# A change to a kernel

A Trainium2 kernel in raw Bass. Each change is traced through the code before it is run; then its result is given, and at the end why.

## The inputs

From the reference program:

~~~python
D_MODEL = 1024
BATCH = 1
SEQ = 512
DEPTH = 1
HEAD_DIM = 64
SWA_Q_HEADS = 8
SWA_KV_HEADS = 2
SWA_WINDOW = 128
FOX_HEADS = 8
BLOCK = 128
ROPE_THETA = 10000.0
N_EXPERTS = 32
TOP_K = 4
D_FF_EXPERT = D_MODEL
SWIGLU_LIMIT = 7.0
SWIGLU_ALPHA = 1.702
EPS = 1e-6
NEG = -1e30
ATTN_SCALE = HEAD_DIM ** -0.5
SWA_Q_W = SWA_Q_HEADS * HEAD_DIM
SWA_KV_W = SWA_KV_HEADS * HEAD_DIM
FOX_W = FOX_HEADS * HEAD_DIM
IN_SPLITS = (SWA_Q_W, SWA_KV_W, SWA_KV_W, FOX_W, FOX_W, FOX_W, FOX_HEADS, 2 * D_MODEL)
IN_W = SWA_Q_W + 2 * SWA_KV_W + 3 * FOX_W + FOX_HEADS + 2 * D_MODEL
kernel_name = "hybrid_swa_sink_fox_moe_block"
_drawn_inputs = setup_inputs
def setup_inputs(seed: int = 0) -> dict:
    key = jax.random.key(seed)
    ks = jax.random.split(key, 24)
    f32 = jnp.float32
    def nrm(k, shape, scale):
        return jax.random.normal(k, shape, f32) * scale
    L = DEPTH
    return {
        "x": nrm(ks[0], (BATCH, SEQ, D_MODEL), 1.0),
        "positions": (jnp.arange(SEQ, dtype=jnp.int32)[None, :]
                      + jax.random.randint(ks[1], (BATCH, 1), 0, 4096, dtype=jnp.int32)),
        "norm1_g": 1.0 + nrm(ks[2], (L, D_MODEL), 0.02),
        "w_in": nrm(ks[3], (L, D_MODEL, IN_W), D_MODEL ** -0.5),
        "b_forget": 3.0 + nrm(ks[4], (L, FOX_HEADS), 0.5),
        "b_gate": nrm(ks[5], (L, 2 * D_MODEL), 0.02),
        "q_norm_swa": 1.0 + nrm(ks[6], (L, HEAD_DIM), 0.02),
        "k_norm_swa": 1.0 + nrm(ks[7], (L, HEAD_DIM), 0.02),
        "sinks": nrm(ks[8], (L, SWA_Q_HEADS), 0.5),
        "q_norm_fox": 1.0 + nrm(ks[9], (L, HEAD_DIM), 0.02),
        "k_norm_fox": 1.0 + nrm(ks[10], (L, HEAD_DIM), 0.02),
        "w_o_swa": nrm(ks[11], (L, SWA_Q_W, D_MODEL), SWA_Q_W ** -0.5),
        "w_o_fox": nrm(ks[12], (L, FOX_W, D_MODEL), FOX_W ** -0.5),
        "w_out": nrm(ks[13], (L, D_MODEL, D_MODEL), D_MODEL ** -0.5),
        "norm2_g": 1.0 + nrm(ks[14], (L, D_MODEL), 0.02),
        "w_router": nrm(ks[15], (L, D_MODEL, N_EXPERTS), D_MODEL ** -0.5),
        "b_router": nrm(ks[16], (L, N_EXPERTS), 0.01),
        "w_gate_up": nrm(ks[17], (L, N_EXPERTS, D_MODEL, 2 * D_FF_EXPERT), D_MODEL ** -0.5),
        "b_gate_up": nrm(ks[18], (L, N_EXPERTS, 2 * D_FF_EXPERT), 0.01),
        "w_down": nrm(ks[19], (L, N_EXPERTS, D_FF_EXPERT, D_MODEL), D_FF_EXPERT ** -0.5),
        "b_down": nrm(ks[20], (L, N_EXPERTS, D_MODEL), 0.01),
    }
def setup_inputs(seed=0):
    import zlib
    import numpy as np
    out = dict(_drawn_inputs(seed))
    spreads = {}
    factors = {'b_gate': 4.408,
     'q_norm_swa': 3.457,
     'k_norm_swa': 3.969,
     'sinks': 31.057,
     'k_norm_fox': 3.563,
     'b_gate_up': 8.0,
     'b_down': 8.0}
    for name, (base, spread) in spreads.items():
        noise = np.random.default_rng([zlib.crc32(name.encode()), seed]).standard_normal(out[name].shape)
        drawn = base * np.exp(spread * noise) if base else spread * noise
        out[name] = __import__('jax').numpy.asarray(drawn.astype(out[name].dtype))
    for name, factor in factors.items():
        out[name] = (out[name] * factor).astype(out[name].dtype)
    return out
~~~

## The kernel

This version passes the check below. Parts that the changes do not touch are left out, as marked.

~~~python
from contextlib import ExitStack
import numpy as np
import concourse.bass as bass
from concourse import mybir
F32 = mybir.dt.float32
F32R = mybir.dt.float32r
BF16 = mybir.dt.bfloat16
I32 = mybir.dt.int32
ALU = mybir.AluOpType
ACT = mybir.ActivationFunctionType
AX = mybir.AxisListType
P = 128
HD = 64
ROPE_THETA = 10000.0
TOP_K = 4
LIMIT = 7.0
ALPHA = 1.702
EPS = 1e-6
NEG = -1e30
SCALE = HD ** -0.5
GW = 256
SLOTS = 96
MAGIC = 12582912.0
TWO_PI = 2.0 * np.pi
# ... lines 25 to 27 left out
def bc(ap, axis, n):
    new = ap.unsqueeze(axis)
    shape = list(new.shape)
    shape[axis] = n
    return new.broadcast_to(shape)
def hybrid_block(nc, x, positions, norm1_g, w_in, b_forget, b_gate, q_norm_swa, k_norm_swa, sinks,
                 q_norm_fox, k_norm_fox, w_o_swa, w_o_fox, w_out, norm2_g, w_router, b_router,
                 w_gate_up, b_gate_up, w_down, b_down, out):
    T, D = x.shape[1:]
    NB, KD = T // P, D // P
    HF = b_forget.shape[1]
    HQ = sinks.shape[1]
    QW, FW = HQ * HD, HF * HD
    KV = (w_in.shape[2] - QW - 3 * FW - HF - 2 * D) // (2 * HD)
    KVW = KV * HD
    QKV = QW + 2 * KVW + 3 * FW
    E, F = w_gate_up.shape[1], w_down.shape[2]
    F2 = 2 * F
    assert (NB, KD, HQ, HF, KV, E, F, QKV) == (4, 8, 8, 8, 2, 32, 1024, 2304)
    KA, VA, QF = QW, QW + KVW, QW + 2 * KVW
    KF, VF = QF + FW, QF + 2 * FW
    FL, GATE = QKV, QKV + HF
    SWA_H, FOX_H = HQ + KV, 2 * HF
    N_QKV, N_GATE, N_O, N_OUT = QKV // GW, 2 * D // GW, D // GW, D // GW
    G_GATE, G_O = N_QKV, N_QKV + N_GATE
    G_OUT = G_O + N_O
    G_END = G_OUT + N_OUT
    MAX_EXTRA = T * TOP_K // SLOTS
    LEVELS = -(-T // SLOTS) - 1
    ITEMS = E + MAX_EXTRA + 1
    N_AT, LAST_AT = 63, 62
# ... lines 59 to 63 left out
    with ExitStack() as ctx:
# ... lines 65 to 67 left out
            def __init__(self, size):
                self.start, self.end = Region.top, Region.top + size
                self.at = self.start
                Region.top = self.end
                assert self.end <= nc.sbuf_usable_end, (self.end, nc.sbuf_usable_end)
            def rewind(self, offset=0):
                self.at = self.start + offset
            def put(self, name, shape, dt=F32):
                size = int(np.prod(shape[1:])) * (2 if dt == BF16 else 4)
                t = nc.alloc_sbuf_tensor_at(name, shape, dt, offset=self.at)
                self.at += (size + 31) // 32 * 32
                assert self.at <= self.end, (name, self.at - self.end)
                return t
        K = 1024
# ... lines 82 to 96 left out
        gu_head = hold.put("gu_head", [P, 6, F2])
# ... lines 98 to 111 left out
        x_tok = xreg.put("x_tok", [P, NB, D])
# ... lines 113 to 137 left out
        aT = r2.put("aT", [P, KD, SLOTS])
        r2.at -= KD * SLOTS * 4
        aT_l = r2.put("aT_l", [P, KD, SLOTS], F32R)
# ... lines 141 to 167 left out
        aT_h = work.put("aT_h", [P, KD, SLOTS], F32R)
# ... lines 169 to 171 left out
        HN = SWA_H + FOX_H
# ... lines 173 to 197 left out
        bf_bc = const.put("bf_bc", [P, HF])
        sink_bc = const.put("sink_bc", [P, HQ])
        sink8 = const.put("sink8", [P, HQ])
        brt = const.put("brt", [P, E])
        w_rt = const.put("w_rt", [P, KD, E])
        g_sw = const.put("g_sw", [P, 2, HD])
        g_fx = const.put("g_fx", [P, 2])
        pos_i = const.put("pos_i", [P, NB], I32)
# ... lines 206 to 225 left out
        items = r2.put("items", [1, 64], I32)
# ... lines 227 to 235 left out
        ps = ctx.enter_context(nc.psum_tensor("ps", [P, 8, 512], F32))
# ... lines 237 to 239 left out
        h2_dram = nc.dram_tensor("h2_dram", (T, D), F32, kind="Internal").ap()
        acc_dram = nc.dram_tensor("acc_dram", (T + SLOTS, D), F32, kind="Internal").ap()
        BIG = 8.0 * T
# ... lines 243 to 248 left out
        w_dn_v = w_down.rearrange("l e (j k p) n -> (l e) j p k n", p=P, k=2)
        def sem(name):
            return ctx.enter_context(nc.semaphore(name))
        x_in = [sem(f"x_in{c}") for c in range(NB)]
        rows_in, small_in, wfl_in = sem("rows_in"), sem("small_in"), sem("wfl_in")
        stage_in = [sem("stage_in0"), sem("stage_in1")]
        b_dn_in = sem("b_dn_in")
        gu_in = [sem(f"gu_in{k}") for k in range(KD)]
        dn_in = [sem(f"dn_in{j}") for j in range(4)]
        pool_step, dve_step = sem("pool_step"), sem("dve_step")
        consts, ident_done, squared = sem("consts"), sem("ident_done"), sem("squared")
        var_ready, rstd_ready, hn_ready = sem("var_ready"), sem("rstd_ready"), sem("hn_ready")
        hT_ps, hT_hi, hT_ready = sem("hT_ps"), sem("hT_hi"), sem("hT_ready")
        rows_ps, vcol_ready, bgu_ready = sem("rows_ps"), sem("vcol_ready"), sem("bgu_ready")
        split_hi, split_lo = sem("split_hi"), sem("split_lo")
        group_done, group_out = sem("group_done"), sem("group_out")
# ... lines 265 to 283 left out
        bdn_ps, bdn_out, acc_set = sem("bdn_ps"), sem("bdn_out"), sem("acc_set")
        items_ready, zero_ready = sem("items_ready"), sem("zero_ready")
        sel_ready, list_ps, idx_ready, xg_in = sem("sel_ready"), sem("list_ps"), sem("idx_ready"), sem("xg_in")
        xT_ps, xT_ready = sem("xT_ps"), sem("xT_ready")
        gu_used = [sem(f"gu_used{k}") for k in range(KD)]
        g_biased, gu_out, g_ready, u_ready = sem("g_biased"), sem("gu_out"), sem("g_ready"), sem("u_ready")
        sig_ready, gs_ready, a_whole = sem("sig_ready"), sem("gs_ready"), sem("a_whole")
        a_hi, a_ready = sem("a_hi"), sem("a_ready")
# ... lines 292 to 295 left out
        dn_used = [sem(f"dn_used{j}") for j in range(4)]
        idx_s_ready, added, turn = sem("idx_s_ready"), sem("added"), sem("turn")
        y_ready, y_free = sem("y_ready"), sem("y_free")
        out_done = sem("out_done")
        def gu_chunk(k):
            return gu_head[:, k, :] if k < 6 else gu_tail[:, k - 6, :]
        def split_columns(chunk):
            return chunk.rearrange("p (a b n) -> p a b n", a=2, b=2)[:, :, 1, :]
        def gu_low(k):
            return split_columns(gu_head_l[:, k, :] if k < 6 else gu_tail_l[:, k - 6, :])
        units = [(c, b, h) for c in range(NB) for b in (0, 1) for h in range(8)]
        NU = len(units)
        QKT = [(s, j) for s in range(4) for j in range((HQ // 2, KV, HF // 2, HF // 2)[s])]
        QKT_BANK = (4, 5, 2, 3)
        def width(n):
            c, fox, _ = units[n]
            return (c + 1) * P if fox else min(c + 1, 2) * P
        block = ctx.enter_context(nc.Block())
        @block.sync
        def _(sp):
            for c in range(NB):
                sp.dma_start(x_tok[:, c, :], x_v[:, c, :]).then_inc(x_in[c], 16)
            for g in range(G_END):
                if g >= 2:
                    sp.wait_ge(split_lo, g - 1)
                dst, s = st_w[:, g % 2], stage_in[g % 2]
                if g < G_O:
                    c0 = g * GW if g < G_GATE else GATE + (g - G_GATE) * GW
                    sp.dma_start(dst, w_in_v[:, :, c0:c0 + GW]).then_inc(s, 16)
                elif g < G_OUT:
                    c0 = (g - G_O) * GW
                    sp.dma_start(dst[:, 0:4], w_oa_v[:, :, c0:c0 + GW]).then_inc(s, 16)
                    sp.dma_start(dst[:, 4:8], w_ob_v[:, :, c0:c0 + GW]).then_inc(s, 16)
                else:
                    c0 = (g - G_OUT) * GW
                    sp.dma_start(dst, w_out_v[:, :, c0:c0 + GW]).then_inc(s, 16)
                if g == 0:
                    sp.dma_start(wfl[:, :, 0:HF], w_in_v[:, :, FL:FL + HF]).then_inc(wfl_in, 16)
            def load_gu(e, k):
                src = w_gu_v[e, k] if isinstance(e, int) else w_gu_v[bass.ds(e, 1), k].rearrange("a p n -> (a p) n")
                sp.dma_start(gu_chunk(k), src).then_inc(gu_in[k], 16)
            def load_dn(e, j):
                src = w_dn_v[e, j] if isinstance(e, int) else w_dn_v[bass.ds(e, 1), j].rearrange("a p k n -> (a p) k n")
                sp.dma_start(wdn[:, j, :, :], src).then_inc(dn_in[j], 16)
            sp.wait_ge(m_sum, KD)
            for k in range(6):
                load_gu(0, k)
            sp.wait_ge(split_lo, G_END)
            for k in range(6, KD):
                load_gu(0, k)
            sp.wait_ge(group_done, G_END)
            for j in range(4):
                load_dn(0, j)
            for c in range(NB):
                sp.dma_start(b_dn[c * E:(c + 1) * E, :], b_down[0]).then_inc(b_dn_in, 16)
            for c in range(NB):
                sp.wait_ge(h2_ready, c + 1)
                sp.dma_start(h2_dram[c * P:(c + 1) * P, :], h2n[:, c, :]).then_inc(h2_stored, 16)
            for k in range(KD):
                sp.wait_ge(gu_used[k], 1)
                load_gu(1, k)
            sp.wait_ge(items_ready, 1)
            last = sp.value_load(items[0:1, LAST_AT:LAST_AT + 1], min_val=E - 1, max_val=E + MAX_EXTRA - 1)
            with sp.Fori(1, last) as i:
                e1 = sp.value_load(items[0:1, bass.ds(i + 1, 1)], min_val=0, max_val=E - 1)
                e = sp.value_load(items[0:1, bass.ds(i, 1)], min_val=0, max_val=E - 1)
                for k in range(KD):
                    sp.wait_ge(gu_used[k], i + 1)
                    load_gu(e1, k)
                for j in range(4):
                    sp.wait_ge(dn_used[j], i)
                    load_dn(e, j)
            e = sp.value_load(items[0:1, bass.ds(last, 1)], min_val=0, max_val=E - 1)
            for j in range(4):
                sp.wait_ge(dn_used[j], last)
                load_dn(e, j)
            sp.wait_ge(y_free, last + 2)
            sp.dma_start(out[0], acc_dram[0:T, :]).then_inc(out_done, 16)
            sp.wait_ge(out_done, 16)
        @block.gpsimd
        def _(pool):
            steps = [0]
            def then(ins):
                steps[0] += 1
                ins.then_inc(pool_step, 1)
                pool.wait_ge(pool_step, steps[0])
# ... lines 382 to 423 left out
            def gather():
                g.indirect_dma_start(out=xg[:, :], out_offset=None, in_=h2_dram[:, :],
                                     in_offset=bass.IndirectOffsetOnAxis(ap=idx_g[:, :], axis=0)).then_inc(xg_in, 16)
            def add_rows(n, column):
                pool.wait_ge(consts, 1)
                pool.wait_ge(y_ready, n + 1)
                g.tensor_copy(idx_s[:, :], idx_all[:, column]).then_inc(idx_s_ready, 1)
                pool.wait_ge(acc_set, 32)
                pool.wait_ge(idx_s_ready, n)
                g.indirect_dma_start(out=acc_dram[:, :],
                                     out_offset=bass.IndirectOffsetOnAxis(ap=idx_s[:, :], axis=0),
                                     in_=ysb[:, :], in_offset=None, compute_op=ALU.add).then_inc(added, 16)
                pool.wait_ge(added, n * 16)
                pool.sem_inc(y_free, 1)
# ... lines 438 to 454 left out
        def _(act):
            sc = nc.scalar
            act.dma_start(vec_rows[0:8, :], norm1_g[0].rearrange("(r c) -> r c", c=P)).then_inc(rows_in, 16)
            act.dma_start(vec_rows[8:16, :], norm2_g[0].rearrange("(r c) -> r c", c=P)).then_inc(rows_in, 16)
            act.dma_start(vec_rows[16:32, :], b_gate[0].rearrange("(r c) -> r c", c=P)).then_inc(rows_in, 16)
            act.dma_start(bgu_rows[:, :], b_gate_up[0]).then_inc(rows_in, 16)
            act.dma_start(bf_bc[:, :], b_forget[0].partition_broadcast(P)).then_inc(small_in, 16)
            act.dma_start(sink_bc[:, :], sinks[0].partition_broadcast(P)).then_inc(small_in, 16)
            act.dma_start(brt[:, :], b_router[0].partition_broadcast(P)).then_inc(small_in, 16)
            act.dma_start(g_sw[:, 0, :], q_norm_swa[0].partition_broadcast(P)).then_inc(small_in, 16)
            act.dma_start(g_sw[:, 1, :], k_norm_swa[0].partition_broadcast(P)).then_inc(small_in, 16)
            act.dma_start(w_rt[:, :, :], w_router[0].rearrange("(k p) e -> p k e", p=P)).then_inc(small_in, 16)
            with nc.allow_non_contiguous_dma(reason="a few hundred words onto partitions"):
                act.dma_start(pos_i[:, :], positions[0].rearrange("(c p) -> p c", p=P)).then_inc(small_in, 16)
                for a, w in enumerate((q_norm_fox, k_norm_fox)):
                    for half in (0, 1):
                        act.dma_start(g_fx[half * HD:(half + 1) * HD, a:a + 1],
                                      w[0].rearrange("(d o) -> d o", o=1)).then_inc(small_in, 16)
            for c in range(NB):
                act.wait_ge(x_in[c], 16)
                sc.activation(hn_tok[:, c, :], x_tok[:, c, :], ACT.Square,
                              accum_out=ssq[:, 0, c:c + 1]).then_inc(squared, 1)
            def split_high(g):
                act.wait_ge(stage_in[g % 2], stage_waits[g])
                if g >= 2:
                    act.wait_ge(group_done, g - 1)
                sc.copy(st_h[:, g % 2], st_w[:, g % 2]).then_inc(split_hi, 1)
# ... lines 482 to 552 left out
            def keep_odd(k):
                act.wait_ge(h2T_ps, k + 1)
                sc.activation(h2T[:, k, :], ps[:, 5, :], ACT.Identity,
                              scale=vcol[:, 8 + k:9 + k]).then_inc(h2T_out[1], 1)
# ... lines 557 to 575 left out
            def sigmoid(i, first=False):
                act.wait_ge(g_ready, i + 1)
                if not first:
                    act.wait_ge(gs_ready, i)
                sc.activation(act_s[:, :, :], act_g[:, :, :], ACT.Sigmoid, scale=ALPHA).then_inc(sig_ready, 1)
            def down_high(n, js=range(4)):
                for j in js:
                    act.wait_ge(consts, 1)
                    act.wait_ge(dn_in[j], n * 16)
                    sc.copy(wdn_h[:, j], wdn[:, j]).then_inc(dn_hi, 1)
            def act_high(i):
                act.wait_ge(a_whole, i + 1)
                sc.copy(aT_h[:, :, :], aT[:, :, :]).then_inc(a_hi, 1)
            def gate_up_high(n, ks):
                for k in ks:
                    act.wait_ge(consts, 1)
                    act.wait_ge(gu_in[k], n * 16 + 16)
                    if k < 4:
                        act.wait_ge(gu_used[k + 4], n)
                    else:
                        act.wait_ge(gu_used[k - 4], n + 1)
                    sc.copy(gu_hi[:, k % 4], split_columns(gu_chunk(k))).then_inc(gu_hi_done, 1)
            def rows_high(n):
                act.wait_ge(xT_ready, n + 1)
                sc.copy(xT_h[:, :, :], xT[:, :, :]).then_inc(xT_hi, 1)
            def keep_rows(i):
                act.wait_ge(rows_done, i)
                for half in (0, 1):
                    sc.copy(gu_tok[:, half, :], ps[0:SLOTS, 1 + 2 * half, :]).then_inc(rows_kept, 1)
            def weigh(n, column):
                act.wait_ge(consts, 1)
                act.wait_ge(dn_used[3], n)
                act.wait_ge(y_free, n)
                sc.activation(ysb[:, :].rearrange("p (b n) -> p b n", b=2), ps[0:SLOTS, 4:6, :], ACT.Identity,
                              scale=gate_all[:, column]).then_inc(y_ready, 1)
            act.wait_ge(bdn_out, 8)
            act.dma_start(acc_dram[0:T, :].rearrange("(c p) d -> p c d", p=P), x_tok[:, :, :]).then_inc(acc_set, 16)
            act.wait_ge(zero_ready, 1)
            act.dma_start(acc_dram[T:T + SLOTS, :], zero_rows[:, :]).then_inc(acc_set, 16)
# ... lines 615 to 622 left out
            def act_item(i, ahead=True):
                for j in range(4):
                    down_high(i, (j,))
                    gate_up_high(i, (4 + j,))
                keep_rows(i)
                if ahead:
                    rows_high(i + 1)
                    gate_up_high(i + 1, range(4))
                sigmoid(i)
                act_high(i)
                weigh(i, bass.ds(i - 1, 1))
            last = act.value_load(items[0:1, LAST_AT:LAST_AT + 1], min_val=E - 1, max_val=E + MAX_EXTRA - 1)
            with act.Fori(1, last) as i:
                act_item(i)
            act_item(last, ahead=False)
            n_items = act.value_load(items[0:1, N_AT:N_AT + 1], min_val=E, max_val=E + MAX_EXTRA)
            down_high(n_items)
            weigh(n_items, bass.ds(n_items - 1, 1))
        @block.vector
        def _(dve):
            v = nc.vector
            steps = [0]
            def then(ins):
                steps[0] += 1
                ins.then_inc(dve_step, 1)
                dve.wait_ge(dve_step, steps[0])
            def split_low(g):
                dve.wait_ge(split_hi, g + 1)
                v.tensor_tensor(st_l[:, g % 2], st_w[:, g % 2], st_h[:, g % 2].bitcast(F32),
                                ALU.subtract).then_inc(split_lo, 1)
            dve.wait_ge(squared, NB)
            v.tensor_scalar(ssq[:, 0, :], ssq[:, 0, :], 1.0 / D, EPS, ALU.mult, ALU.add).then_inc(var_ready, 1)
# ... lines 655 to 657 left out
            for c in range(NB):
                v.tensor_scalar(hn_tok[:, c, :], x_tok[:, c, :], rstd[:, 0, c:c + 1], None, ALU.mult).then_inc(hn_ready, 1)
            split_low(0)
            dve.wait_ge(vcol_ready, 1)
            for k in range(KD):
                dve.wait_ge(hT_hi, k + 1)
                v.scalar_tensor_tensor(out=hT_l[:, k, :], in0=ps[:, k % 4, :], scalar=vcol[:, k:k + 1],
                                       in1=hT_h[:, k, :].bitcast(F32), op0=ALU.mult,
                                       op1=ALU.subtract).then_inc(hT_ready, 1)
            split_low(1)
            dve.wait_ge(wfl_hi, 1)
            v.tensor_tensor(wfl_hl[:, :, 32:64], wfl[:, :, :], wfl_hl[:, :, 0:32].bitcast(F32),
                            ALU.subtract).then_inc(wfl_ready, 1)
            dve.wait_ge(rows_ps, 2)
            v.tensor_copy(bgu[:, :, :].rearrange("p e j -> p j e"),
                          ps[:, 7, :].rearrange("p (j e) -> p j e", e=E)).then_inc(bgu_ready, 1)
            dve.wait_ge(consts, 1)
            dve.wait_ge(small_in, 16 * 11)
            then(v.tensor_copy(pos_f[:, :], pos_i[:, :]))
            then(v.tensor_tensor(ang[:, :, :], bc(pos_f[:, :], 2, HD // 2), bc(inv[:, :], 1, NB), ALU.mult))
# ... lines 678 to 752 left out
            def finish_block(u):
                c, b = u // 2, u % 2
                dve.wait_ge(probs, 8 * u + 8)
                sums = den[:, 8 * u:8 * u + 8]
                if b == 0:
                    dve.wait_ge(snk_exp, c + 1)
                    then(v.tensor_tensor(sums, sums, snk[:, :], ALU.add))
                then(v.reciprocal(rden[:, 8 * u:8 * u + 8], sums))
                dve.wait_ge(pv_done, 8 * u + 8)
                v.tensor_tensor(o_tok[:, c, b * QW:(b + 1) * QW].rearrange("p (h d) -> p h d", d=HD),
                                ps[:, 6 + b, :].rearrange("p (h d) -> p h d", d=HD),
                                bc(rden[:, 8 * u:8 * u + 8], 2, HD), ALU.mult).then_inc(o_out, 1)
# ... lines 765 to 790 left out
            def merge_low(j):
                dve.wait_ge(m_hi, j + 1)
                v.tensor_tensor(mT_l[:, j, :], merge_s[:, j % 2, :], mT_h[:, j, :].bitcast(F32),
                                ALU.subtract).then_inc(m_ready, 1)
# ... lines 795 to 814 left out
            def keep_even(k):
                dve.wait_ge(h2T_ps, k + 1)
                v.tensor_scalar(h2T[:, k, :], ps[:, 4, :], vcol[:, 8 + k:9 + k], None, ALU.mult).then_inc(h2T_out[0], 1)
# ... lines 818 to 869 left out
            def pick(i, first=False):
                if not first:
                    dve.wait_ge(list_ps, i)
                for c in range(NB):
                    ins = v.tensor_scalar(sel[:, c, :], iota_f[:, 0:SLOTS],
                                          slot_tab[:, c, i:i + 1] if isinstance(i, int) else slot_tab[:, c, bass.ds(i, 1)],
                                          None, ALU.is_equal)
                ins.then_inc(sel_ready, 1)
            def index(i, first=False):
                col = slice(i, i + 1) if isinstance(i, int) else bass.ds(i, 1)
                dve.wait_ge(list_ps, i + 1)
                if not first:
                    dve.wait_ge(xg_in, i * 16)
                v.tensor_scalar(idx_g[:, :], list_v[:, 0:1], BIG, float(T - 1), ALU.add, ALU.min)
                v.tensor_scalar(idx_all[:, col], list_v[:, 0:1], BIG, spare[0:SLOTS, :], ALU.add, ALU.min)
                v.tensor_copy(gate_all[:, col], list_v[:, 1:2]).then_inc(idx_ready, 1)
            def move_rows(i, first=False):
                dve.wait_ge(xT_ps, i + 1)
                if not first:
                    dve.wait_ge(gu_used[KD - 1], i)
                v.tensor_tensor(xT[:, :, :], xT_ps_v, bc(vcol[:, 8:8 + KD], 2, SLOTS), ALU.mult).then_inc(xT_ready, 1)
            def rows_low(n):
                dve.wait_ge(xT_hi, n)
                v.tensor_tensor(xT_l[:, :, :], xT[:, :, :], xT_h[:, :, :].bitcast(F32), ALU.subtract).then_inc(xT_split, 1)
            def gate_up_low(n, ks):
                for k in ks:
                    dve.wait_ge(gu_hi_done, n * KD + (k + 1))
                    v.tensor_tensor(gu_low(k), split_columns(gu_chunk(k)), gu_hi[:, k % 4].bitcast(F32),
                                    ALU.subtract).then_inc(gu_split, 1)
            def activate(i, e, first=False, ahead=True):
                at = bgu[:, e, :] if isinstance(e, int) else bgu[:, bass.ds(e, 1), :].rearrange("p a j -> p (a j)")
                if not first:
                    dve.wait_ge(a_ready, i)
                if first:
                    dve.wait_ge(gu_used[KD - 1], 1)
                else:
                    dve.wait_ge(gu_turned, i)
# ... lines 907 to 917 left out
                dve.wait_ge(gs_ready, i + 1)
                dve.wait_ge(u_ready, i + 1)
                if not first:
                    dve.wait_ge(dn_used[3], i)
                v.scalar_tensor_tensor(out=aT[:, :, :], in0=act_u[:, :, :], scalar=1.0, in1=act_g[:, :, :],
                                       op0=ALU.add, op1=ALU.mult).then_inc(a_whole, 1)
                dve.wait_ge(a_hi, i + 1)
                v.tensor_tensor(aT_l[:, :, :], aT[:, :, :], aT_h[:, :, :].bitcast(F32),
                                ALU.subtract).then_inc(a_ready, 1)
            def down_low(n, js=range(4)):
                for j in js:
                    dve.wait_ge(dn_hi, n * 4 + (j + 1))
                    v.tensor_tensor(wdn_l[:, j], wdn[:, j], wdn_h[:, j].bitcast(F32),
                                    ALU.subtract).then_inc(dn_lo, 1)
            pick(0, first=True)
            index(0, first=True)
            then(v.tensor_scalar(ext[:, :], cnt[:, :], float(SLOTS), None, ALU.is_gt))
            for j in range(2, LEVELS + 1):
                then(v.scalar_tensor_tensor(out=ext[:, :], in0=cnt[:, :], scalar=float(SLOTS * j), in1=ext[:, :],
                                            op0=ALU.is_gt, op1=ALU.add))
            then(v.tensor_tensor_scan(ext_in[:, :], ext[:, :], zeros[:, 0:E], 0.0, ALU.add, ALU.add))
            v.tensor_tensor(ext_ex[:, :], ext_in[:, :], ext[:, :], ALU.subtract)
            number = iota_f[:, 0:MAX_EXTRA]
# ... lines 941 to 948 left out
            then(v.tensor_scalar(items_f[:, N_AT:N_AT + 1], ext_in[0:1, E - 1:E], float(E), None, ALU.add))
            v.tensor_copy(items[:, :], items_f[:, :]).then_inc(items_ready, 1)
            move_rows(0, first=True)
            pick(1)
# ... lines 953 to 957 left out
            for c in range(NB):
                then(v.tensor_tensor(onehot_t[:, :, :], onehot[:, :, :], bc(r_gt[:, c, :], 1, MAX_EXTRA), ALU.mult))
                then(v.tensor_reduce(row_tab[:, c, E:E + MAX_EXTRA, 1], onehot_t[:, :, :], AX.X, ALU.add))
                then(v.tensor_tensor(onehot_t[:, :, :], onehot[:, :, :], bc(slot_tab[:, c, 0:E], 1, MAX_EXTRA), ALU.mult))
                then(v.tensor_reduce(slot_tab[:, c, E:E + MAX_EXTRA], onehot_t[:, :, :], AX.X, ALU.add))
                then(v.tensor_tensor(slot_tab[:, c, E:E + MAX_EXTRA], slot_tab[:, c, E:E + MAX_EXTRA], item_b[:, :],
                                     ALU.subtract))
                for m in (2 * c, 2 * c + 1):
                    n0 = m % 2 * 512
                    dve.wait_ge(bdn_ps, m + 1)
                    v.tensor_tensor(x_tok[:, c, n0:n0 + 512], x_tok[:, c, n0:n0 + 512], ps[:, 4 + m % 2, :],
                                    ALU.add).then_inc(bdn_out, 1)
            dve.sem_inc(gu_split, KD)
            dve.sem_inc(dn_lo, 4)
            move_rows(1)
            activate(0, 0, first=True)
            dve.wait_ge(bdn_out, 8)
            v.memset(need[:, 0:1], 0.0).then_inc(y_ready, 1)
            def dve_item(i, ahead=True):
                e = dve.value_load(items[0:1, bass.ds(i, 1)], min_val=0, max_val=E - 1)
                pick(i + 1)
                for j in range(4):
                    down_low(i, (j,))
                    gate_up_low(i, (4 + j,))
                    if j == 1:
                        index(i + 1)
                move_rows(i + 1)
                activate(i, e, ahead=ahead)
            last = dve.value_load(items[0:1, LAST_AT:LAST_AT + 1], min_val=E - 1, max_val=E + MAX_EXTRA - 1)
            with dve.Fori(1, last) as i:
                dve_item(i)
            dve_item(last, ahead=False)
            n_items = dve.value_load(items[0:1, N_AT:N_AT + 1], min_val=E, max_val=E + MAX_EXTRA)
            down_low(n_items)
        @block.tensor
        def _(pe):
            pe.wait_ge(ident_done, 1)
            pe.wait_ge(rows_in, 64)
            pe.transpose(ps[:, 6, 0:32], vec_rows[:, :], ident[0:32, 0:32]).then_inc(rows_ps, 1)
            for j in range(2 * KD):
# ... lines 998 to 1007 left out
            def rows_times_group(dst, xh, xl, wh, wl, waits):
                n = xh.shape[1]
                for k in range(n):
                    if waits:
                        pe.wait_ge(m_ready, k + 1)
                    pe.matmul(dst, xh[:, k], wh[:, k], start=(k == 0), stop=False)
                    pe.matmul(dst, xh[:, k], wl[:, k], start=False, stop=False)
                    ins = pe.matmul(dst, xl[:, k], wh[:, k], start=False, stop=(k == n - 1))
                return ins
            def group_times_rows(dst, wh, wl, xh, xl):
                n = wh.shape[1]
                for k in range(n):
                    pe.matmul(dst, wh[:, k], xh[:, k], start=(k == 0), stop=False)
                    pe.matmul(dst, wh[:, k], xl[:, k], start=False, stop=False)
                    ins = pe.matmul(dst, wl[:, k], xh[:, k], start=False, stop=(k == n - 1))
                return ins
            def token_group(bank, buffer, xh, xl, waits=False):
                for c in range(NB):
                    dst = ps[:, bank + c // 2, c % 2 * GW:(c % 2 + 1) * GW]
                    s = slice(c * P, (c + 1) * P)
                    ins = rows_times_group(dst, xh[:, :, s], xl[:, :, s], st_h[:, buffer], st_l[:, buffer],
                                           waits and c == 0)
                ins.then_inc(group_done, 1)
            pe.wait_ge(hT_ready, KD)
# ... lines 1032 to 1053 left out
            def gate_group(b):
                for d in (0, 1):
                    s = slice(d * P, (d + 1) * P)
                    ins = group_times_rows(ps[:, 2 * b + d, :], st_h[:, b, :, s], st_l[:, b, :, s], hT_h, hT_l)
                ins.then_inc(group_done, 1)
# ... lines 1059 to 1096 left out
            def unit_transposes(n):
                pe.wait_ge(probs, n + 1)
                if n >= 2:
                    pe.wait_ge(pT_ready, n - 1)
                for kb in range(width(n) // P):
                    ins = pe.transpose(ps[:, 4 + n % 2, kb * P:(kb + 1) * P], p_sb[:, n % 3, kb * P:(kb + 1) * P], ident[:, :])
                ins.then_inc(pT_ps, 1)
            def unit_values(n):
                c, fox, h = units[n]
                u, nk = n // 8, width(n) // P
                pe.wait_ge(pT_ready, n + 1)
                if n % 8 == 0 and u >= 2:
                    pe.wait_ge(o_out, u - 1)
                v0 = VF + h * HD if fox else VA + h // (HQ // KV) * HD
                for kb in range(nk):
                    ins = pe.matmul(ps[:, 6 + fox, h * HD:(h + 1) * HD], pT_sb[:, n % 2, kb * P:(kb + 1) * P],
                                    tok[:, c + 1 - nk + kb, v0:v0 + HD], start=(kb == 0), stop=(kb == nk - 1))
                ins.then_inc(pv_done, 1)
# ... lines 1115 to 1144 left out
            def turn_x1(m):
                pe.wait_ge(x1_ready, m + 1)
                for k in (2 * m, 2 * m + 1):
                    if k >= 2:
                        pe.wait_ge(h2T_out[k % 2], k // 2)
                    for c in range(NB):
                        ins = pe.transpose(ps[:, 4 + k % 2, c * P:(c + 1) * P], x_tok[:, c, k * P:(k + 1) * P], ident[:, :])
                    ins.then_inc(h2T_ps, 1)
            def route(m):
                for k in (2 * m, 2 * m + 1):
                    pe.wait_ge(h2T_out[k % 2], k // 2 + 1)
                    for c in range(NB):
                        ins_logits[0] = pe.matmul(ps[:, 6, c * E:(c + 1) * E], h2T[:, k, c * P:(c + 1) * P], w_rt[:, k, :],
                                                  start=(k == 0 and c == 0), stop=(k == KD - 1), skip_group_check=True)
# ... lines 1159 to 1182 left out
            def lists(i, first=False):
                pe.wait_ge(sel_ready, i + 1)
                if not first:
                    pe.wait_ge(idx_ready, i)
                for c in range(NB):
                    rhs = row_tab[:, c, i, :] if isinstance(i, int) else \
                        row_tab[:, c, bass.ds(i, 1), :].rearrange("p a t -> p (a t)")
                    ins = pe.matmul(list_v, sel[:, c, :], rhs, start=(c == 0), stop=(c == NB - 1))
                ins.then_inc(list_ps, 1)
            def turn_rows(i, first=False):
                pe.wait_ge(xg_in, i * 16 + 16)
                if not first:
                    pe.wait_ge(xT_ready, i)
                for k in range(KD):
                    ins = pe.transpose(xT_ps_v[:, k], xg[:, k * P:(k + 1) * P], ident[0:SLOTS, 0:SLOTS])
                ins.then_inc(xT_ps, 1)
            def bias_rows(c):
                pe.wait_ge(gateT_ready, 1)
                pe.wait_ge(b_dn_in, 16 * NB)
                for m in (2 * c, 2 * c + 1):
                    if m >= 2:
                        pe.wait_ge(bdn_out, m - 1)
                    pe.matmul(ps[:, 4 + m % 2, :], gateT[c * E:(c + 1) * E, :],
                              b_dn[c * E:(c + 1) * E, m % 2 * 512:(m % 2 + 1) * 512], start=True, stop=True).then_inc(bdn_ps, 1)
            def gate_up(i, first=False):
                if first:
                    pe.wait_ge(xT_ready, 1)
                else:
                    pe.wait_ge(xT_split, i)
                    pe.wait_ge(gu_out, i)
                for k in range(KD):
                    if first:
                        pe.wait_ge(gu_in[k], 16)
                    else:
                        pe.wait_ge(gu_split, i * KD + (k + 1))
                        for half in (0, 1):
                            dst, w_h, w_l = ps[0:SLOTS, 1 + 2 * half, :], gu_hi[:, k % 4, half, :], gu_low(k)[:, half, :]
                            pe.matmul(dst, xT_h[:, k, :], w_h, start=(k == 0), stop=False)
                            pe.matmul(dst, xT_h[:, k, :], w_l, start=False, stop=False)
                            ins = pe.matmul(dst, xT_l[:, k, :], w_h, start=False, stop=(k == KD - 1))
                        if k == KD - 1:
                            ins.then_inc(rows_done, 1)
                    for f in range(2 * KD) if first else (*range(0, 4), *range(8, 12)):
                        ins = pe.matmul(gu_v[:, f], gu_chunk(k)[:, f * P:(f + 1) * P], xT[:, k, :],
                                        start=(k == 0 and f % 4 == 0), stop=(k == KD - 1), skip_group_check=True)
                    ins.then_inc(gu_used[k], 1)
                    if k == 1:
                        lists(i + 1)
                    if first and 2 <= k < 2 + NB:
                        bias_rows(k - 2)
            def turn_gate_up(i):
                for half in (0, 1):
                    pe.wait_ge(rows_kept, i * 2)
                    for j in range(4):
                        ins = pe.transpose(gu_v[:, 8 * half + 4 + j], gu_tok[:, half, j * P:(j + 1) * P],
                                           ident[0:SLOTS, 0:SLOTS])
                ins.then_inc(gu_turned, 1)
            def down(n):
                pe.wait_ge(a_ready, n)
                pe.wait_ge(y_ready, n)
                for j in range(4):
                    pe.wait_ge(dn_lo, n * 4 + (j + 1))
                    for k in (0, 1):
                        f = 2 * j + k
                        a_h, a_l = aT_h[:, f, :], aT_l[:, f, :]
                        for half in (0, 1):
                            s = slice(half * 512, (half + 1) * 512)
                            w_h, w_l = wdn_h[:, j, k, s], wdn_l[:, j, k, s]
                            pe.matmul(ps[0:SLOTS, 4 + half, :], a_h, w_h, start=(f == 0), stop=False)
                            pe.matmul(ps[0:SLOTS, 4 + half, :], a_h, w_l, start=False, stop=False)
                            ins = pe.matmul(ps[0:SLOTS, 4 + half, :], a_l, w_h, start=False, stop=(f == KD - 1))
                    ins.then_inc(dn_used[j], 1)
            lists(0, first=True)
            turn_rows(0, first=True)
            gate_up(0, first=True)
            turn_rows(1)
            pe.wait_ge(items_ready, 1)
            n_items = pe.value_load(items[0:1, N_AT:N_AT + 1], min_val=E, max_val=E + MAX_EXTRA)
            with pe.Fori(1, n_items) as i:
                gate_up(i)
                turn_rows(i + 1)
                turn_gate_up(i)
                down(i)
            down(n_items)
_INS = ["x", "positions", "norm1_g", "w_in", "b_forget", "b_gate", "q_norm_swa", "k_norm_swa", "sinks",
        "q_norm_fox", "k_norm_fox", "w_o_swa", "w_o_fox", "w_out", "norm2_g", "w_router", "b_router",
        "w_gate_up", "b_gate_up", "w_down", "b_down"]
def kernel(**inputs):
    import numpy as _np
    import concourse.bacc as _bacc
# ... lines 1273 to 1275 left out
    for name in _INS:
        a = _np.ascontiguousarray(inputs[name])
        arrays[f"in_{name}_dram"] = a
        args.append(nc.dram_tensor(f"in_{name}_dram", a.shape, mybir.dt.from_np(a.dtype), kind="ExternalInput").ap())
    args.append(nc.dram_tensor("out_0_dram", inputs["x"].shape, F32, kind="ExternalOutput").ap())
# ... lines 1281 to 1284 left out
~~~

## The check

Each version is built for the chip and then run in the instruction-level simulator with its race detector on. The run must end, and the outputs must be finite and agree with the reference within bounds. A version can fail by a data race, a semaphore race, a deadlock, NaN or inf, wrong values, a read of memory that it has not written, or a refusal by the build. The simulator fills memory that was never written with NaN and refuses most reads of bytes that still belong to an earlier tile. The race detector takes semaphore waits and drains, with what follows from them, as order. Queue order serves between TensorE's matmuls and transposes, except in the row-tile case below; on another engine it does not order a compute instruction's write after an earlier compute instruction's read, whatever the distance. It also counts as data races, when nothing orders them, two engines on one PSUM bank and 32-partition quadrant, reads included; two matmuls from different row tiles of one tiling mode into one bank and quadrant; and two Pool instructions in which different Q7 cores both read or both write the same 16 partitions, the cores being counted from each operand's start partition. A wait on an engine's compute instruction covers its earlier compute instructions. Most reads of SBUF or PSUM bytes last written under another tensor's name are refused, padding included.

## Change 1, to the kernel above

~~~diff
--- before.py
+++ after.py
@@ -331,6 +331,19 @@
                     sp.dma_start(dst, w_out_v[:, :, c0:c0 + GW]).then_inc(s, 16)
                 if g == 0:
                     sp.dma_start(wfl[:, :, 0:HF], w_in_v[:, :, FL:FL + HF]).then_inc(wfl_in, 16)
+                if g == 1:
+                    sp.dma_start(bf_bc[:, :], b_forget[0].partition_broadcast(P)).then_inc(small_in, 16)
+                    sp.dma_start(sink_bc[:, :], sinks[0].partition_broadcast(P)).then_inc(small_in, 16)
+                    sp.dma_start(brt[:, :], b_router[0].partition_broadcast(P)).then_inc(small_in, 16)
+                    sp.dma_start(g_sw[:, 0, :], q_norm_swa[0].partition_broadcast(P)).then_inc(small_in, 16)
+                    sp.dma_start(g_sw[:, 1, :], k_norm_swa[0].partition_broadcast(P)).then_inc(small_in, 16)
+                    sp.dma_start(w_rt[:, :, :], w_router[0].rearrange("(k p) e -> p k e", p=P)).then_inc(small_in, 16)
+                    with nc.allow_non_contiguous_dma(reason="a few hundred words onto partitions"):
+                        sp.dma_start(pos_i[:, :], positions[0].rearrange("(c p) -> p c", p=P)).then_inc(small_in, 16)
+                        for a, w in enumerate((q_norm_fox, k_norm_fox)):
+                            for half in (0, 1):
+                                        sp.dma_start(g_fx[half * HD:(half + 1) * HD, a:a + 1],
+                                                              w[0].rearrange("(d o) -> d o", o=1)).then_inc(small_in, 16)
             def load_gu(e, k):
                 src = w_gu_v[e, k] if isinstance(e, int) else w_gu_v[bass.ds(e, 1), k].rearrange("a p n -> (a p) n")
                 sp.dma_start(gu_chunk(k), src).then_inc(gu_in[k], 16)
@@ -344,13 +357,16 @@
             for k in range(6, KD):
                 load_gu(0, k)
             sp.wait_ge(group_done, G_END)
-            for j in range(4):
+            for j in (0, 1):
                 load_dn(0, j)
             for c in range(NB):
                 sp.dma_start(b_dn[c * E:(c + 1) * E, :], b_down[0]).then_inc(b_dn_in, 16)
             for c in range(NB):
                 sp.wait_ge(h2_ready, c + 1)
                 sp.dma_start(h2_dram[c * P:(c + 1) * P, :], h2n[:, c, :]).then_inc(h2_stored, 16)
+            for j in (2, 3):
+                sp.wait_ge(xg_in, 16)
+                load_dn(0, j)
             for k in range(KD):
                 sp.wait_ge(gu_used[k], 1)
                 load_gu(1, k)
@@ -367,8 +383,9 @@
                     load_dn(e, j)
             e = sp.value_load(items[0:1, bass.ds(last, 1)], min_val=0, max_val=E - 1)
             for j in range(4):
-                sp.wait_ge(dn_used[j], last)
-                load_dn(e, j)
+                sp.wait_ge(gu_used[j], last + 1)
+                sp.dma_start(gu_head[:, j, :].rearrange("p (k n) -> p k n", k=2),
+                             w_dn_v[bass.ds(e, 1), j].rearrange("a p k n -> (a p) k n")).then_inc(dn_in[j], 16)
             sp.wait_ge(y_free, last + 2)
             sp.dma_start(out[0], acc_dram[0:T, :]).then_inc(out_done, 16)
             sp.wait_ge(out_done, 16)
@@ -458,18 +475,6 @@
             act.dma_start(vec_rows[8:16, :], norm2_g[0].rearrange("(r c) -> r c", c=P)).then_inc(rows_in, 16)
             act.dma_start(vec_rows[16:32, :], b_gate[0].rearrange("(r c) -> r c", c=P)).then_inc(rows_in, 16)
             act.dma_start(bgu_rows[:, :], b_gate_up[0]).then_inc(rows_in, 16)
-            act.dma_start(bf_bc[:, :], b_forget[0].partition_broadcast(P)).then_inc(small_in, 16)
-            act.dma_start(sink_bc[:, :], sinks[0].partition_broadcast(P)).then_inc(small_in, 16)
-            act.dma_start(brt[:, :], b_router[0].partition_broadcast(P)).then_inc(small_in, 16)
-            act.dma_start(g_sw[:, 0, :], q_norm_swa[0].partition_broadcast(P)).then_inc(small_in, 16)
-            act.dma_start(g_sw[:, 1, :], k_norm_swa[0].partition_broadcast(P)).then_inc(small_in, 16)
-            act.dma_start(w_rt[:, :, :], w_router[0].rearrange("(k p) e -> p k e", p=P)).then_inc(small_in, 16)
-            with nc.allow_non_contiguous_dma(reason="a few hundred words onto partitions"):
-                act.dma_start(pos_i[:, :], positions[0].rearrange("(c p) -> p c", p=P)).then_inc(small_in, 16)
-                for a, w in enumerate((q_norm_fox, k_norm_fox)):
-                    for half in (0, 1):
-                        act.dma_start(g_fx[half * HD:(half + 1) * HD, a:a + 1],
-                                      w[0].rearrange("(d o) -> d o", o=1)).then_inc(small_in, 16)
             for c in range(NB):
                 act.wait_ge(x_in[c], 16)
                 sc.activation(hn_tok[:, c, :], x_tok[:, c, :], ACT.Square,
@@ -629,14 +634,14 @@
                     rows_high(i + 1)
                     gate_up_high(i + 1, range(4))
                 sigmoid(i)
-                act_high(i)
+                if ahead:
+                    act_high(i)
                 weigh(i, bass.ds(i - 1, 1))
             last = act.value_load(items[0:1, LAST_AT:LAST_AT + 1], min_val=E - 1, max_val=E + MAX_EXTRA - 1)
             with act.Fori(1, last) as i:
                 act_item(i)
             act_item(last, ahead=False)
             n_items = act.value_load(items[0:1, N_AT:N_AT + 1], min_val=E, max_val=E + MAX_EXTRA)
-            down_high(n_items)
             weigh(n_items, bass.ds(n_items - 1, 1))
         @block.vector
         def _(dve):
@@ -921,16 +926,24 @@
                     dve.wait_ge(dn_used[3], i)
                 v.scalar_tensor_tensor(out=aT[:, :, :], in0=act_u[:, :, :], scalar=1.0, in1=act_g[:, :, :],
                                        op0=ALU.add, op1=ALU.mult).then_inc(a_whole, 1)
-                dve.wait_ge(a_hi, i + 1)
-                v.tensor_tensor(aT_l[:, :, :], aT[:, :, :], aT_h[:, :, :].bitcast(F32),
-                                ALU.subtract).then_inc(a_ready, 1)
+                if ahead:
+                    dve.wait_ge(a_hi, i + 1)
+                    v.tensor_tensor(aT_l[:, :, :], aT[:, :, :], aT_h[:, :, :].bitcast(F32),
+                                    ALU.subtract).then_inc(a_ready, 1)
             def down_low(n, js=range(4)):
                 for j in js:
                     dve.wait_ge(dn_hi, n * 4 + (j + 1))
                     v.tensor_tensor(wdn_l[:, j], wdn[:, j], wdn_h[:, j].bitcast(F32),
                                     ALU.subtract).then_inc(dn_lo, 1)
+            def add_bias(c):
+                for m in (2 * c, 2 * c + 1):
+                    n0 = m % 2 * 512
+                    dve.wait_ge(bdn_ps, m + 1)
+                    v.tensor_tensor(x_tok[:, c, n0:n0 + 512], x_tok[:, c, n0:n0 + 512], ps[:, 4 + m % 2, :],
+                                    ALU.add).then_inc(bdn_out, 1)
             pick(0, first=True)
             index(0, first=True)
+            add_bias(0)
             then(v.tensor_scalar(ext[:, :], cnt[:, :], float(SLOTS), None, ALU.is_gt))
             for j in range(2, LEVELS + 1):
                 then(v.scalar_tensor_tensor(out=ext[:, :], in0=cnt[:, :], scalar=float(SLOTS * j), in1=ext[:, :],
@@ -962,11 +975,8 @@
                 then(v.tensor_reduce(slot_tab[:, c, E:E + MAX_EXTRA], onehot_t[:, :, :], AX.X, ALU.add))
                 then(v.tensor_tensor(slot_tab[:, c, E:E + MAX_EXTRA], slot_tab[:, c, E:E + MAX_EXTRA], item_b[:, :],
                                      ALU.subtract))
-                for m in (2 * c, 2 * c + 1):
-                    n0 = m % 2 * 512
-                    dve.wait_ge(bdn_ps, m + 1)
-                    v.tensor_tensor(x_tok[:, c, n0:n0 + 512], x_tok[:, c, n0:n0 + 512], ps[:, 4 + m % 2, :],
-                                    ALU.add).then_inc(bdn_out, 1)
+                if c + 1 < NB:
+                    add_bias(c + 1)
             dve.sem_inc(gu_split, KD)
             dve.sem_inc(dn_lo, 4)
             move_rows(1)
@@ -987,8 +997,6 @@
             with dve.Fori(1, last) as i:
                 dve_item(i)
             dve_item(last, ahead=False)
-            n_items = dve.value_load(items[0:1, N_AT:N_AT + 1], min_val=E, max_val=E + MAX_EXTRA)
-            down_low(n_items)
         @block.tensor
         def _(pe):
             pe.wait_ge(ident_done, 1)
@@ -1228,8 +1236,8 @@
                     ins.then_inc(gu_used[k], 1)
                     if k == 1:
                         lists(i + 1)
-                    if first and 2 <= k < 2 + NB:
-                        bias_rows(k - 2)
+                    if first and 2 <= k < 1 + NB:
+                        bias_rows(k - 1)
             def turn_gate_up(i):
                 for half in (0, 1):
                     pe.wait_ge(rows_kept, i * 2)
@@ -1237,6 +1245,15 @@
                         ins = pe.transpose(gu_v[:, 8 * half + 4 + j], gu_tok[:, half, j * P:(j + 1) * P],
                                            ident[0:SLOTS, 0:SLOTS])
                 ins.then_inc(gu_turned, 1)
+            def last_down(n):
+                pe.wait_ge(a_whole, n)
+                pe.wait_ge(y_ready, n)
+                for f in range(KD):
+                    pe.wait_ge(dn_in[f // 2], n * 16)
+                    for half in (0, 1):
+                        w = gu_head[:, f // 2, f % 2 * D + half * 512:f % 2 * D + (half + 1) * 512]
+                        ins = pe.matmul(ps[0:SLOTS, 4 + half, :], aT[:, f, :], w, start=(f == 0), stop=(f == KD - 1))
+                ins.then_inc(dn_used[3], 1)
             def down(n):
                 pe.wait_ge(a_ready, n)
                 pe.wait_ge(y_ready, n)
@@ -1253,6 +1270,7 @@
                             ins = pe.matmul(ps[0:SLOTS, 4 + half, :], a_l, w_h, start=False, stop=(f == KD - 1))
                     ins.then_inc(dn_used[j], 1)
             lists(0, first=True)
+            bias_rows(0)
             turn_rows(0, first=True)
             gate_up(0, first=True)
             turn_rows(1)
@@ -1263,7 +1281,7 @@
                 turn_rows(i + 1)
                 turn_gate_up(i)
                 down(i)
-            down(n_items)
+            last_down(n_items)
 _INS = ["x", "positions", "norm1_g", "w_in", "b_forget", "b_gate", "q_norm_swa", "k_norm_swa", "sinks",
         "q_norm_fox", "k_norm_fox", "w_o_swa", "w_o_fox", "w_out", "norm2_g", "w_router", "b_router",
         "w_gate_up", "b_gate_up", "w_down", "b_down"]
~~~

### Trace

1. Hunks in order.
 - SP at g == 1 issues the eleven `small_in` loads (`bf_bc`, `sink_bc`, `brt`, `g_sw`, `w_rt`, `pos_i`, `g_fx`).
 - SP loads item 0's `wdn` chunks 0 and 1 where all four went before; chunks 2 and 3 follow the `h2_dram` stores and `wait_ge(xg_in, 16)`.
 - SP's final down weights go into `gu_head[:, j]` behind `gu_used[j] >= last + 1`, still incrementing `dn_in[j]`.
 - ACT loses the eleven loads, the last item's `act_high`, and `down_high(n_items)`.
 - DVE skips the last `aT_l`; `add_bias(0)` comes after `index(0)`, the others inside the c loop; `down_low(n_items)` goes.
 - PE runs `bias_rows(0)` after `lists(0)`, `bias_rows(1..3)` at k = 2..4, and `last_down(n_items)` in place of `down(n_items)`: banks 4 and 5, `aT`, `gu_head`, `dn_in`, `a_whole`, `dn_used[3]`.

2. Is `small_in` still complete? Six loads, one for `pos_i`, four for `g_fx`: 11. DVE waits for `16 * 11`, the total, so the order in which the loads land does not matter. SP's `g == 1` has no wait in front of it, and the destinations and sources are the same as before. This count closes. ACT's own reads of these rows lie in lines left out.

3. Can SP's `wait_ge(xg_in, 16)` hang or be met by a mixture? The first gather needs the h2 stores, which SP issues before this wait, and the list indices; none of that needs chunks 2 and 3. `load_gu(1, k)` comes after, and PE's first `gate_up` needs only `gu_in[k] >= 16` and, in `bias_rows`, `b_dn_in >= 16 * NB` from the earlier loads. For a mixture, gather 1 would have to increment before gather 0 has finished. `move_rows(0)` needs `xT_ps >= 1`, hence `turn_rows(0)` with `xg_in >= 16`. The printed `index(1)` waits for `xg_in >= 16` before it raises `idx_ready`. The value 16 therefore belongs to gather 0, given that the gather waits for its index.

4. Bias order. PE: `lists(0)`, then m = 0, 1 into banks 4, 5 with no `bdn_out` wait. DVE: `index(0)` waits `list_ps >= 1`, then `add_bias(0)` waits `bdn_ps >= 1, 2`. Next, k = 2 gives c = 1: m = 2 waits `bdn_out >= 1` and m = 3 waits `>= 2`, both from `add_bias(0)`. k = 4 gives c = 3: m = 6, 7 wait 5 and 6, from `add_bias(2)`. DVE reaches `add_bias(1)` after `pick(1)`, so PE's `lists(1)` at k = 1 has its `sel_ready`. `bdn_out` ends at 8, as ACT expects. No cycle shows.
 The earlier write of `x_tok[:, 0]` formerly followed `move_rows(0)`, and with it `xT_ps`, the gather and the stored h2. Who computes `h2n` from `x_tok`, and behind which wait, is in lines left out. It stays undecided and carries no weight.

5. Last item operands. `gu_head[:, j, :]` has 2F = 2048 floats; viewed as `p (k n)`, k = 2, it is [128, 2, 1024], the shape of one w_down chunk. `last_down` reads chunk `f // 2` at `f % 2 * D + half * 512`: f = 7, half 1 gives 1536..2048 of chunk 3. This matches `f = 2 * j + k`. Both operands are F32 in SBUF, [128, 96] and [128, 512], and each output is one bank. The DMA rewrites each whole chunk under the name `gu_head`, so the bytes read were written under that name. `aT` is written in full under its own name, and the aliased `aT_l` is skipped for this item.

6. Does the DMA overwrite `gu_head[:, j]` too soon? `gate_up(0)` raises `gu_used[j]` to 1, and `gate_up(last)` to last + 1. Its matmuls waited `gu_split >= last * 8 + j + 1`, which covers the DVE pass and, through `gu_hi_done`, the ACT copy. The increment sits on the last matmul of the chunk. The bytes are free.

7. The counts at the tail. `a_whole` reaches last + 1 = n, `y_ready` n is waited as before, and one `dn_used[3]` increment brings it to n for `weigh(n_items)`. SP still waits `y_free >= last + 2`. The banks 4 and 5 are read by ACT only after `dn_used[3] >= n`. No hang.

8. Now `dn_in[j]`. Loads per j: number 1 for item 0, number i + 1 in trip i. Take last = 31. Trip 30 waits `dn_used[0] >= 30` and issues load 31 (item 30), which brings `dn_in[0]` to 496. Its consumer is ACT's `down_high(31)`: `act.wait_ge(dn_in[j], n * 16)`, value 496. The final load is number 32, to 512.
 Before, it stood behind `dn_used[j] >= last`: `down(31)` had run, so ACT's 496 wait had passed and load 31 had landed. That wait left with the block. The new guard is `gu_used[j] >= last + 1` = 32.

9. Does `gu_used[0] >= 32` imply that load 31 has landed? PE gives it in `gate_up(31)`, k = 0, which comes after `down(30)` and before `down(31)`. `gate_up(31)` waits on `xT_split`, `gu_out` and `gu_split >= 249`. ACT's high part for this chunk is `gate_up_high(i + 1, range(4))` in `act_item(30)`, before `act_item(31)` runs `down_high(31, (0,))`. `dve_item` itself calls only `gate_up_low(i, (4 + j,))`, so the low parts of chunks 0 to 3 belong to the partly left out `activate`, called for item 30 ahead of `down_low(31)`. The printed waits there, `a_ready`, `gu_turned`, `gs_ready`, `u_ready`, `dn_used[3] >= 30`, `a_hi`, name no `dn_in`. `down(30)` used load 30, not 31.
 So `gate_up(31)` can finish k = 0 while load 31 is in flight and ACT has not reached its wait for 496.

10. Does a middle or other chunk escape? For j = 3, `gate_up(31)` k = 3 comes from `gate_up_high(31, 3)`, also in `act_item(30)`, guarded by `gu_used[7] >= 31`. No `down_high(31)` wait precedes it, so all four j are exposed. In the loop proper, trip i's load still waits `dn_used[j] >= i`, so ordinary trips are clean.

11. Could SP's queue close it? Both DMAs come from SP, but the Trainium skill's DMA page says completion is not FIFO per issuing engine, that the 16 engines finish independently, and that two DMAs in flight on one semaphore can let the wait pass before the earlier data has landed. Thus `dn_in[0] >= 496` can be met by some increments of load 32 in place of those of load 31. ACT would then read `wdn[:, 0]` while it is being written.

12. Weighing. Layout, bank use, bias reordering and final counts hold on the printed lines. The fault is the missing order between the final load's increments on `dn_in[j]` and ACT's `last * 16` wait. It exists whenever the last item runs, for each j. The DMA writes `gu_head`, so no direct overlap with `wdn` comes first; the exposed data read follows only from the ambiguous wait. Values would probably be right on an ordinary schedule. The forecast is a semaphore race on `dn_in`; the unseen `h2n` reader is a lesser possibility.

Verdict before the run: it fails with a semaphore race (chance of passing: 12 in 100).

### Result

The version failed with a semaphore race.

~~~text
SemaphoreRace: SP (I-431) increments semaphore 118:dn_in0 from 496 to 512 and is not ordered after Activation (I-1209)'s wait for it >= 496, which can be met by SP (I-390) (incremented it to 496) and also by this update: on hardware the wait may pass after either.
~~~

## Trying a fix

Steps 8 to 11 found it: the update 496 to 512 on `dn_in0` is the final load's, the wait `>= 496` is `down_high(31)`'s. `gu_used[j]` orders neither; with the semaphore kept, SP needs proof that ACT passed that wait or that the loads it counts have landed. ACT's `dn_hi` gives it per chunk, without waiting for `down(last)`.

~~~diff
--- before.py
+++ after.py
@@ -385,4 +385,5 @@
             for j in range(4):
                 sp.wait_ge(gu_used[j], last + 1)
+                sp.wait_ge(dn_hi, last * 4 + (j + 1))
                 sp.dma_start(gu_head[:, j, :].rearrange("p (k n) -> p k n", k=2),
                              w_dn_v[bass.ds(e, 1), j].rearrange("a p k n -> (a p) k n")).then_inc(dn_in[j], 16)
~~~

`down_low(last, (j,))` already waits for `dn_hi >= last * 4 + (j + 1)`, so that count comes from the copy after ACT's `dn_in[j]` wait. All four final loads gain this order. No cycle shows: that copy needs only the earlier load, and SP owes ACT nothing else by then. The offset of 4 likely comes from a left-out line. The early `x_tok[:, 0]` write of `add_bias(0)`, against an unseen `h2n` reader, is the main remaining risk. Chance of passing: 83 in 100.

The patched version passed the check.

The patched version passed; it was not run on a chip. The added `dn_hi` wait cures the fault: each final load now follows ACT's wait for the previous load on its semaphore. Load j must now also wait for ACT's copy of `wdn[:, j]`. The new destination `gu_head` and the guard on `gu_used[j]` stay. The offset of 4 rested on a left-out line; the finished run fits it. That the copy needs only the earlier load was too short: for j of 1 to 3 ACT first runs `gate_up_high(last, (3 + j,))`, which waits for `gu_in[3 + j]` and for `gu_used[j - 1] >= last + 1`. Neither needs a final load, so no cycle arises.

## Why change 1 failed

For a wait for at least a count, an uncounted increment that could meet the wait in place of a counted one is safe only when it is ordered after the wait or after the increments that the wait counted. The old guard `dn_used[j] >= last` put the final load behind `down(last)`, and so behind ACT's wait. By the Trainium skill's DMA page, a chip could let ACT copy `wdn[:, j]` before its load has landed. On a chip this was not run.

The trace in hindsight. The forecast of the trace was right, by the right cause. Steps 8 and 9 decided it, and both hold: step 8 found that the guard had left with the block, step 9 that `gu_used[0] >= 32` orders nothing after ACT's wait. The counts that step 8 worked out with last = 31 are those of the message.

Step 9 placed the low parts of chunks 0 to 3 in `activate`, partly left out; the message agrees with the missing order. Step 10's extension to j = 1, 2, 3 rests on the same partly left-out lines, and the message names only `dn_in0`.

Step 3 assumed an unseen gather wait, and the pass of the patched version fits it. Step 4's doubt about who reads `x_tok` for `h2n` is settled for the check by the patched version, which keeps the bias order. Step 12's "Values would probably be right" is a guess about the unpatched version, whose run ended with the race.

To carry over. When a load on a reused DMA semaphore gets a new guard, check for each earlier wait on that semaphore that does not count the load that the guard still orders the load after the wait, or after the increments that the wait counted. That the destination is free does not show this.
